# A change to a kernel

A Trainium2 kernel in Tile for eight cores. Each change is traced through the code before it is run; then its result is given, and at the end why.

## The inputs

From the reference program:

~~~python
D_MODEL = 1024
BATCH = 1
SEQ = 1024
DEPTH = 1
CHUNK = 64
Q_BLOCK = 128
MIX_WIDTH = D_MODEL
GLA_WIDTH = MIX_WIDTH // 2
DSA_WIDTH = MIX_WIDTH - GLA_WIDTH
GLA_HEADS = 4
GLA_DV = GLA_WIDTH // GLA_HEADS
GLA_DK = GLA_DV // 2
GLA_QK = GLA_HEADS * GLA_DK
GLA_LOWRANK = 16
GLA_TAU = 16.0
DSA_HEADS = 8
DSA_DH = DSA_WIDTH // DSA_HEADS
IDX_HEADS = 8
IDX_DIM = 64
TOPK_MAX = 256
D_FF = 2816
LN_EPS = 1e-5
RMS_EPS = 1e-6
DEEPNORM_ALPHA = (2.0 * DEPTH) ** 0.25
DEEPNORM_BETA = (8.0 * DEPTH) ** -0.25
IN_SPLITS = (GLA_QK, GLA_QK, GLA_WIDTH, GLA_WIDTH, GLA_LOWRANK,
             DSA_WIDTH, DSA_WIDTH, DSA_WIDTH, IDX_HEADS * IDX_DIM, IDX_DIM, IDX_HEADS)
IN_TOTAL = 2 * GLA_QK + 2 * GLA_WIDTH + GLA_LOWRANK + 3 * DSA_WIDTH + IDX_HEADS * IDX_DIM + IDX_DIM + IDX_HEADS
kernel_name = "hymba_gla_dsa_macaron_deepnorm"
_drawn_inputs = setup_float32
def setup_float32(seed: int = 0) -> dict:
    key = jax.random.key(0)
    ks = jax.random.split(key, 17)
    nrm = lambda k, shape, fan_in, gain=1.0: jax.random.normal(k, shape, jnp.float32) * (gain * fan_in ** -0.5)
    return {
        "x": jax.random.normal(ks[0], (BATCH, SEQ, D_MODEL), jnp.float32),
        "w_in": nrm(ks[1], (DEPTH, D_MODEL, IN_TOTAL), D_MODEL),
        "w_gla_a2": nrm(ks[2], (DEPTH, GLA_LOWRANK, GLA_QK), GLA_LOWRANK),
        "b_gla_a": 0.1 * jax.random.normal(ks[3], (DEPTH, GLA_QK), jnp.float32),
        "gla_norm_g": 1.0 + 0.02 * jax.random.normal(ks[4], (DEPTH, GLA_DV), jnp.float32),
        "w_out": nrm(ks[5], (DEPTH, MIX_WIDTH, D_MODEL), MIX_WIDTH, DEEPNORM_BETA),
        "ffn1_w_gu": nrm(ks[6], (DEPTH, D_MODEL, 2 * D_FF), D_MODEL),
        "ffn1_w_down": nrm(ks[7], (DEPTH, D_FF, D_MODEL), D_FF, DEEPNORM_BETA),
        "ffn2_w_gu": nrm(ks[8], (DEPTH, D_MODEL, 2 * D_FF), D_MODEL),
        "ffn2_w_down": nrm(ks[9], (DEPTH, D_FF, D_MODEL), D_FF, DEEPNORM_BETA),
        "ln1_g": 1.0 + 0.02 * jax.random.normal(ks[10], (DEPTH, D_MODEL), jnp.float32),
        "ln1_b": 0.02 * jax.random.normal(ks[11], (DEPTH, D_MODEL), jnp.float32),
        "ln2_g": 1.0 + 0.02 * jax.random.normal(ks[12], (DEPTH, D_MODEL), jnp.float32),
        "ln2_b": 0.02 * jax.random.normal(ks[13], (DEPTH, D_MODEL), jnp.float32),
        "ln3_g": 1.0 + 0.02 * jax.random.normal(ks[14], (DEPTH, D_MODEL), jnp.float32),
        "ln3_b": 0.02 * jax.random.normal(ks[15], (DEPTH, D_MODEL), jnp.float32),
    }
def setup_float32(seed=0):
    import zlib
    import numpy as np
    out = dict(_drawn_inputs(seed))
    spreads = {}
    factors = {'b_gla_a': 6.666,
     'gla_norm_g': 24.136,
     'ln2_g': 2.863,
     'ln2_b': 2.716,
     'ln3_g': 8.246,
     'ln3_b': 8.229}
    for name, (base, spread) in spreads.items():
        noise = np.random.default_rng([zlib.crc32(name.encode()), seed]).standard_normal(out[name].shape)
        drawn = base * np.exp(spread * noise) if base else spread * noise
        out[name] = __import__('jax').numpy.asarray(drawn.astype(out[name].dtype))
    for name, factor in factors.items():
        out[name] = (out[name] * factor).astype(out[name].dtype)
    return out
def setup_inputs():
    return {k: jnp.asarray(v).astype(jnp.bfloat16) for k, v in setup_float32(0).items()}
~~~

## The kernel

This version passes the check below. Parts that the changes do not touch are left out, as marked.

~~~python
import numpy as np
from concourse import mybir, bass
from concourse.libnrt import PhysicalAddress, get_dma_mask_from_physical, logical_to_physical_core_id
BF = mybir.dt.bfloat16
F16 = mybir.dt.float16
F32 = mybir.dt.float32
ALU = mybir.AluOpType
ACT = mybir.ActivationFunctionType
AX = mybir.AxisListType
ALPHA = 2.0 ** 0.25
LN_EPS = 1e-5
RMS_EPS = 1e-6
GQ, GK, GV, GG, GA = 0, 256, 512, 1024, 1536
DQ, DK, DV, IQ, IK, IW = 1552, 2064, 2576, 3088, 3600, 3664
FF = 2816
HF = FF // 2
CLAMP = 38.0
NBIS = 12
BIG = 2.0 ** 100
DEPTH = 3
SWAP_EV = (3, 5)
LAST = 0.125 / 2 ** (NBIS - 1)
def input_shard_spec():
    return {"x": (None, ("core_a", "core_b"), None)}
def target(arm, r):
    lg = arm.logical - arm.logical % 8 + r
    phys = logical_to_physical_core_id(lg, arm.node_id_4, trn_type="TRN2")
    pa = PhysicalAddress.from_phys(phys, node_id=arm.node_id_4)
    return dict(pid=pa.pnc, routing_id=pa.rid), get_dma_mask_from_physical(int(arm) % 128, phys)
def consts():
    import ml_dtypes
    bf = ml_dtypes.bfloat16
    ident = np.eye(128).astype(bf)
    tri = np.triu(np.ones((128, 128)))
    neg = np.zeros((16, 1024), np.float32)
    for c in range(16):
        neg[c, 64 * (c + 1):] = -1e20
    pref = np.zeros((8, 72), np.float32)
# ... lines 39 to 44 left out
def kernel(tc, ins, outs):
# ... lines 46 to 58 left out
    G = [list(range(8))]
    V, S, T, PL = nc.vector, nc.scalar, nc.tensor, nc.gpsimd
    pid = nc.sync.partition_id()
    h = pid % 2
    with tc.sbuf_pool(name="sb", bufs=1) as P, tc.sbuf_pool(name="wp", bufs=20) as WP, \
            tc.sbuf_pool(name="rot", bufs=2) as RP, \
            tc.manual_schedule(engines={mybir.EngineType.PE, mybir.EngineType.Activation,
                                        mybir.EngineType.DVE, mybir.EngineType.Pool}):
        pr = P.tile([128, 1024], BF, name="pr")
        ik_all = P.tile([128, 8, 128], BF, name="ik_all")
        kv_all = P.tile([128, 8, 1024], BF, name="kv_all")
        st_all = P.tile([128, 8, 130], F32, name="st_all")
        fin = P.tile([128, 8, 1024], BF, name="fin")
        PL.memset(fin[:, 1:8, :].rearrange("p a b -> p (a b)").bitcast(F32), 0.0)
        xs = P.tile([128, 2, 1024], BF, name="xs")
        nc.sync.dma_start(out=xs[:, 0, :], in_=x[0, bass.ds(h * 128, 128), :])
        ident = P.tile([128, 128], BF, name="ident")
        nc.scalar.dma_start(out=ident[:], in_=ident_d[:, :])
        lnp = P.tile([32, 128], BF, name="lnp")
        for i, nm in enumerate(["ln1_g", "ln1_b", "ln2_g", "ln2_b"]):
            nc.scalar.dma_start(out=lnp[8 * i:8 * i + 8, :], in_=ins[nm][0].rearrange("(k p) -> k p", p=128))
        chain = []
        def weight_dma(**kw):
            d = nc.sync.dma_start(**kw)
            if len(chain) >= DEPTH:
                tc.add_manual_dep(d.ins, chain[-DEPTH].ins.name,
                                  mybir.DependencyInfo(mybir.DependencyClass.Sync, mybir.DependencyReason.DATA),
                                  reason="queue depth")
            chain.append(d)
        def wtile():
            return WP.tile([128, 8, 256], BF, name="w")
        def load_cols(src, c0, n=256, dst=None, d0=0):
            t = dst if dst is not None else wtile()
            weight_dma(out=t[:, :, d0:d0 + n],
                              in_=src.rearrange("(k p) c -> p k c", p=128)[:, :, bass.ds(c0, n)])
            return t
        g1, u1 = [], []
        for j in range(5):
            g1.append(load_cols(gu1, h * HF + j * 256))
            if j == 0:
                nc.sync.dma_start(out=xs[:, 1, :], in_=x[0, bass.ds(128 - h * 128, 128), :])
# ... lines 100 to 102 left out
        last1 = t
        def load_rows(src, r0, nblk):
            t = wtile()
            v = t[:].rearrange("p k c -> p (k c)").rearrange("p (b c) -> p b c", c=1024)
            weight_dma(out=v[:, 0:nblk, :],
                              in_=src[bass.ds(r0, nblk * 128), :].rearrange("(b p) c -> p b c", p=128))
            return v
        neg = P.tile([128, 1024], BF, name="neg")
        posm = P.tile([128, 1024], BF, name="posm", tag="b3")
# ... lines 112 to 114 left out
        pref = P.tile([128, 72], F32, name="pref")
        nc.sync.dma_start(out=pref[:], in_=pref_d[bass.ds(pid, 1), :].partition_broadcast(128))
        tri = P.tile([128, 128], BF, name="tri")
        nc.sync.dma_start(out=tri[:], in_=tri_d[:, :])
        cum = P.tile([128, 128], F32, name="cum")
        nc.sync.dma_start(out=cum[:], in_=cum_d[:, :])
        a2 = P.tile([16, 256], BF, name="a2")
        nc.sync.dma_start(out=a2[:], in_=ins["w_gla_a2"][0])
        bgl = P.tile([1, 256], BF, name="bgl")
        nc.sync.dma_start(out=bgl[:], in_=ins["b_gla_a"][0:1, :])
        gng = P.tile([128, 128], BF, name="gng")
        nc.sync.dma_start(out=gng[:], in_=ins["gla_norm_g"][0:1, :].partition_broadcast(128))
        def bc_row(nm, tag, eng=nc.scalar):
            t = P.tile([128, 1024], BF, name=nm + "b", tag=tag)
            eng.dma_start(out=t[:], in_=ins[nm][0:1, :].partition_broadcast(128))
            return t
        d1 = []
        for j in range(6):
            n = 2 if j < 5 else 1
            v = load_rows(dn1, h * HF + j * 256, n)
            d1 += [v[:, i, :] for i in range(n)]
        wi = wtile()
# ... lines 137 to 139 left out
        dkw = [load_cols(w_in, DK + 256 * i) for i in range(2)]
        dvw = [load_cols(w_in, DV + 256 * i) for i in range(2)]
        dqw = [load_cols(w_in, DQ + 256 * i) for i in range(2)]
        gb1, bb1 = bc_row("ln1_g", "gb", nc.sync), bc_row("ln1_b", "bb", nc.sync)
        gqw = load_cols(w_in, GQ)
# ... lines 145 to 160 left out
        c004 = P.tile([128, 1], F32, name="c004")
        V.memset(c004[:], 0.004)
        c80 = P.tile([128, 1], F32, name="c80")
        V.memset(c80[:], 80.0)
        stepc = P.tile([128, NBIS, 2], F32, name="stepc")
# ... lines 166 to 169 left out
        ones = P.tile([1, 128], BF, name="ones")
        V.memset(ones[:], 1.0)
        epsl = P.tile([128, 1], F32, name="epsl")
        V.memset(epsl[:], LN_EPS)
        epsr = P.tile([128, 1], F32, name="epsr")
        V.memset(epsr[:], RMS_EPS)
        def bn_half(st, v, i):
            V.bn_stats(st[:, i, :], v[:, i * 512:(i + 1) * 512])
        def layer_z(st, v, nm, z):
            mv = P.tile([128, 2], F32, name="mv" + nm)
            V.bn_aggr(mv[:], st[:])
            r = P.tile([128, 1], F32, name="rstd" + nm)
            S.activation(r[:], mv[:, 1:2], ACT.Ln, bias=epsl[:])
            S.activation(r[:], r[:], ACT.Exp, scale=-0.5)
            for i in range(2):
                V.tensor_scalar(z[:, i * 512:(i + 1) * 512], v[:, i * 512:(i + 1) * 512], mv[:, 0:1], r[:],
                                op0=ALU.subtract, op1=ALU.mult)
        def to_T(PP, z, gb, dst):
            for g in range(2):
                ps = PP.tile([128, 8, 128], BF, name="tr")
                for k in range(4 * g, 4 * g + 4):
                    T.transpose(ps[:, k, :], z[:, k * 128:(k + 1) * 128], ident[:])
                for k in range(4 * g, 4 * g + 4):
                    gs, bs = gb[:, k:k + 1], gb[:, 8 + k:9 + k]
                    if not g:
                        S.activation(dst[:, k, :], ps[:, k, :], ACT.Identity, scale=gs, bias=bs)
                    else:
                        V.tensor_scalar(dst[:, k, :], ps[:, k, :], gs, bs, op0=ALU.mult, op1=ALU.add)
        cc_cm = tc.collective(replica_groups=G, shared_outs=[pr[:], ik_all[:], kv_all[:], st_all[:], fin[:]], sems=12)
        with cc_cm as cc:
            s_pr, s_ik, s_kv, s_st = cc.sems[0:4]
            s_fin = cc.sems[4:12]
            with tc.psum_pool(name="ps1", bufs=2) as PP:
                def mm():
                    return PP.tile([128, 512], F32, name="mm", bufs=6)
                xT = P.tile([128, 8, 256], BF, name="xT", tag="xT")
                for tk in range(2):
                    ps = PP.tile([128, 8, 128], BF, name="tr")
# ... lines 208 to 210 left out
                psl = PP.tile([128, 32], BF, name="psl", tag="tr")
                T.transpose(psl[:], lnp[:], ident[0:32, 0:32])
                lnT = P.tile([128, 32], F32, name="lnT")
                V.tensor_copy(lnT[:], psl[:])
                hT = P.tile([128, 11, 256], BF, name="hT", tag="hT")
                for j in range(11):
# ... lines 217 to 227 left out
                    sg = RP.tile([128, 256], BF, name="sg")
                    S.activation(sg[:], ps[:, 0:256], ACT.Silu)
                    V.tensor_tensor(hT[:, j, :], sg[:], ps[:, 256:512], op=ALU.mult)
                snd = P.tile([128, 1024], BF, name="snd", tag="b1")
                v1 = P.tile([128, 1024], F32, name="v1", tag="fA")
                bn1 = P.tile([128, 2, 6], F32, name="bn1")
                pre = P.tile([128, 1024], F32, name="pre", tag="fB")
                S.preload_act_table_set("natural_log_exp_and_others")
                for tk in (1, 0):
                    for nb in range(2):
                        sl = slice(nb * 512, (nb + 1) * 512)
                        ps = mm()
                        for k in range(11):
                            T.matmul(ps[:], hT[:, k, tk * 128:(tk + 1) * 128],
                                     d1[k][:, sl], start=(k == 0), stop=(k == 10))
                        if tk == 1:
                            S.activation(snd[:, sl], ps[:], ACT.Copy, scale=0.5)
                        else:
                            V.scalar_tensor_tensor(v1[:, sl], ps[:], 0.5, pre[:, sl], op0=ALU.mult, op1=ALU.add)
                            bn_half(bn1, v1, nb)
                    if tk == 1:
                        for arm in tc.SwitchCoreId([mybir.EngineType.Pool]):
                            r = arm.logical % 8
                            tg, m = target(arm, r ^ 1)
                            cc.remote_dma(pr[:], snd[:], remote_sem=s_pr, dma_engine_mask=m, **tg)
                            cc.wait_inc(s_pr, bin(m).count("1"), acquire=[pr[:]])
                        V.scalar_tensor_tensor(pre[:], xs[:, 0, :], ALPHA, pr[:], op0=ALU.mult, op1=ALU.add)
                z1 = P.tile([128, 1024], BF, name="z1", tag="b2")
                layer_z(bn1, v1, "1", z1)
                y1T = P.tile([128, 8, 128], BF, name="y1T", tag="yT")
                to_T(PP, z1, lnT[:, 0:16], y1T)
                def projT(ps, wt, c0, m=128, o=0):
                    for k in range(8):
                        T.matmul(ps[0:m, o:o + 128], wt[:, k, c0:c0 + m], y1T[:, k, :], start=(k == 0), stop=(k == 7))
                def projN(ps, w2):
                    for i, wt in enumerate(w2):
                        for k in range(8):
                            T.matmul(ps[:, i * 256:(i + 1) * 256], y1T[:, k, :], wt[:, k, :],
                                     start=(k == 0), stop=(k == 7))
                ikT = P.tile([128, 128], BF, name="ikT")
                ps = mm()
                projT(ps, wi, 0)
                V.tensor_copy(ikT[:], ps[:, 0:128])
                inc = cc.remote_dma_broadcast_einops(ik_all[:], ikT[:], remote_sem=s_ik, repeat="R p f -> S p R f")
                cc.wait_inc(s_ik, inc, acquire=[ik_all[:]])
                iqT = P.tile([128, 4, 128], BF, name="iqT")
                ps = mm()
                for b in range(4):
                    projT(ps, iqw[b // 2], (b % 2) * 128, 128, b * 128)
                S.activation(iqT[:].rearrange("p a b -> p (a b)"), ps[:], ACT.Copy)
                iw = P.tile([128, 8], F32, name="iw")
# ... lines 279 to 282 left out
                dg = P.tile([128, 8, 128], BF, name="dg", tag="b5")
                for hh in range(8):
                    V.tensor_scalar(dg[:, hh, :], ident[:], iw[:, hh:hh + 1], None, op0=ALU.mult)
                kv = P.tile([128, 1024], BF, name="kv")
                ps = mm()
                for b in range(4):
                    projT(ps, dkw[b // 2], (b % 2) * 128, 128, b * 128)
                V.tensor_copy(kv[:, 0:512], ps[:])
                ps = mm()
                projN(ps, dvw)
                S.activation(kv[:, 512:1024], ps[:], ACT.Copy)
                inc = cc.remote_dma_broadcast_einops(kv_all[:], kv[:], remote_sem=s_kv, repeat="R p f -> S p R f")
                cc.wait_inc(s_kv, inc, acquire=[kv_all[:]])
                ay1 = P.tile([128, 1024], BF, name="ay1")
                PL.tensor_tensor(ay1[:], z1[:], gb1[:], op=ALU.mult)
                PL.tensor_tensor(ay1[:], ay1[:], bb1[:], op=ALU.add)
                sc = [mm() for _ in range(2)]
                def score_raw(hh, nb):
                    hp = slice((hh % 2) * 64, (hh % 2) * 64 + 64)
                    ps = mm()
                    T.matmul(ps[:], iqT[hp, hh // 2, :], ik_all[hp, nb * 4:nb * 4 + 4, :], start=True, stop=True)
                    return ps
                sm = P.tile([128, 1024], F32, name="sm", tag="fA")
                junk = P.tile([128, 1024], F32, name="junk", tag="fB")
                mxx = P.tile([128, 2], F32, name="mxx")
                mnn = P.tile([128, 2], F32, name="mnn")
                scl = P.tile([128, 1], F32, name="scl")
                mid = P.tile([128, 1], F32, name="mid")
                def minmax(nb):
                    sl = slice(nb * 512, (nb + 1) * 512)
                    V.tensor_tensor_reduce(sm[:, sl], sc[nb][:], neg[:, sl], 1.0 / 0.49,
                                           mxx[:, 0:1] if nb else -3e38, op0=ALU.add, op1=ALU.max,
                                           accum_out=mxx[:, nb:nb + 1])
                    V.tensor_tensor_reduce(junk[:, sl], sc[nb][:], posm[:, sl], -1.0 / 0.49,
                                           mnn[:, 0:1] if nb else -3e38, op0=ALU.add, op1=ALU.max,
                                           accum_out=mnn[:, nb:nb + 1])
# ... lines 319 to 322 left out
                for i, (hh, nb) in enumerate(order):
# ... lines 324 to 327 left out
                    rl = RP.tile([128, 512], BF, name="rl", bufs=4)
# ... lines 329 to 337 left out
                V.reciprocal(scl[:], scl[:])
                V.scalar_tensor_tensor(mid[:], mnn[:, 1:2], scl[:], c004[:], op0=ALU.mult, op1=ALU.add)
                s16 = P.tile([128, 1024], F16, name="s16")
                S.activation(s16[:], sm[:], ACT.Relu, scale=scl[:], bias=mid[:])
                jk16 = P.tile([128, 1024], F16, name="jk16", tag="b4")
                tcur = P.tile([128, NBIS + 1], F32, name="tcur")
                tpm = P.tile([128, NBIS, 2], F32, name="tpm")
                acc = P.tile([128, NBIS], F32, name="acc")
                V.memset(tcur[:, 0:1], 0.25)
                def bisect(i):
                    V.tensor_scalar(jk16[:], s16[:], tcur[:, i:i + 1], -255.5, op0=ALU.is_ge, op1=ALU.add,
                                    accum_out=acc[:, i:i + 1])
                    V.tensor_scalar(tpm[:, i, :], stepc[:, i, :], tcur[:, i:i + 1], None, op0=ALU.add)
                    V.scalar_tensor_tensor(tcur[:, i + 1:i + 2], acc[:, i:i + 1], tpm[:, i, 0:1], tpm[:, i, 1:2],
                                           op0=ALU.min, op1=ALU.max)
                for i in range(NBIS):
                    bisect(i)
                lohi = P.tile([128, 2], F32, name="lohi")
                V.tensor_scalar(lohi[:, 0:1], tcur[:, NBIS:NBIS + 1], -LAST, 1e-4, op0=ALU.add, op1=ALU.max)
                V.tensor_scalar(lohi[:, 1:2], tcur[:, NBIS:NBIS + 1], LAST, None, op0=ALU.add)
                af = P.tile([128, NBIS], F32, name="af")
                need = P.tile([128, 1], F32, name="need")
                V.tensor_scalar(af[:], acc[:], 0.0, -2000.0, op0=ALU.is_ge, op1=ALU.mult)
                nlo = P.tile([128, 1024], BF, name="nlo", tag="b1")
                nhi = P.tile([128, 1024], BF, name="nhi", tag="b2")
# ... lines 363 to 367 left out
                sb = P.tile([128, 1024], BF, name="sb")
                V.scalar_tensor_tensor(sb[:], junk[:], need[:], nhi[:], op0=ALU.is_gt, op1=ALU.mult)
                V.tensor_tensor(sb[:], sb[:], nlo[:], op=ALU.min)
                gaT = P.tile([16, 128], BF, name="gaT")
# ... lines 372 to 374 left out
                gqk = P.tile([128, 4, 128], BF, name="gqk")
# ... lines 376 to 386 left out
                xa = P.tile([128, 256], F32, name="xa")
                ab = P.tile([128, 256], F32, name="ab")
# ... lines 389 to 392 left out
                la = P.tile([128, 256], F32, name="la")
# ... lines 394 to 396 left out
                gv = P.tile([128, 512], BF, name="gv")
# ... lines 398 to 401 left out
                bT = P.tile([128, 2, 128], F32, name="bT")
                S.activation(bT[:], psb[:, 0:256].rearrange("p (a b) -> p a b", a=2), ACT.Copy)
                stt = P.tile([128, 130], F32, name="stt")
                eq = P.tile([128, 2, 128], F32, name="eq")
                ek = P.tile([128, 2, 128], F32, name="ek")
                ekd = P.tile([128, 2, 128], BF, name="ekd")
                eqd = P.tile([128, 2, 128], BF, name="eqd")
                kd = P.tile([128, 2, 128], BF, name="kd")
                qd = P.tile([128, 2, 128], BF, name="qd")
                ke = P.tile([128, 2, 128], BF, name="ke")
                qe = P.tile([128, 2, 128], BF, name="qe")
                for p in range(2):
                    S.activation(ekd[:, p, :], bT[:, p, :], ACT.Exp, scale=-1.0, bias=bT[:, p, 127:128])
                PL.tensor_copy(stt[:, 128:130], bT[:, :, 127])
                PL.tensor_tensor(kd[:], gkT, ekd[:], op=ALU.mult)
                S.activation(eqd[:], bT[:], ACT.Exp)
                dqT = P.tile([128, 4, 128], BF, name="dqT")
                ps = mm()
                for b in range(4):
                    projT(ps, dqw[b // 2], (b % 2) * 128, 128, b * 128)
                S.activation(dqT[:].rearrange("p a b -> p (a b)"), ps[:], ACT.Copy)
                psk = PP.tile([128, 2, 128], BF, name="psk", tag="tr")
                for p in range(2):
                    T.transpose(psk[:, p, :], kd[:, p, :], ident[:])
                kdt = P.tile([128, 2, 128], BF, name="kdt")
# ... lines 427 to 435 left out
                inc = cc.remote_dma_broadcast_einops(st_all[:], stt[:], remote_sem=s_st, repeat="R p f -> S p R f")
                cc.wait_inc(s_st, inc, acquire=[st_all[:]])
                for p in range(2):
                    PL.tensor_scalar(eq[:, p, :], bT[:, p, :], bT[:, p, 63:64], CLAMP, op0=ALU.subtract, op1=ALU.min)
# ... lines 440 to 442 left out
                PL.tensor_tensor(qd[:], gqT, eqd[:], op=ALU.mult)
                PL.tensor_tensor(qe[:], gqT, eq[:], op=ALU.mult)
                PL.tensor_tensor(ke[:], gkT, ek[:], op=ALU.mult)
                ps = mm()
                projN(ps, ggw)
                gg = P.tile([128, 512], BF, name="gg")
                egg = P.tile([128, 512], F32, name="egg")
                S.activation(gg[:], ps[:], ACT.Copy)
                S.activation(egg[:], ps[:], ACT.Relu, bias=c80[:])
                S.activation(egg[:], egg[:], ACT.Exp, scale=-1.0, bias=c80[:])
                S.activation(egg[:], egg[:], ACT.Ln, bias=1.0)
                S.activation(egg[:], egg[:], ACT.Exp, scale=-1.0)
                psA = [mm() for _ in range(2)]
                for hh in range(4):
                    hp = slice((hh % 2) * 64, (hh % 2) * 64 + 64)
                    T.matmul(psA[hh % 2][:, (hh // 2) * 128:(hh // 2) * 128 + 128], ke[hp, hh // 2, :],
                             qe[hp, hh // 2, :], start=True, stop=True)
                AT = P.tile([128, 4, 128], BF, name="AT")
                for e in range(2):
                    S.activation(AT[:, 2 * e:2 * e + 2, :].rearrange("p a b -> p (a b)"), psA[e][:, 0:256], ACT.Copy)
                PL.tensor_tensor(AT[:], AT[:], tri[:].unsqueeze(1).to_broadcast([128, 4, 128]), op=ALU.mult)
                PL.tensor_tensor(egg[:], egg[:], gg[:], op=ALU.mult)
                gb2, bb2 = bc_row("ln2_g", "gb", nc.sync), bc_row("ln2_b", "bb", nc.sync)
            with tc.psum_pool(name="ps2", bufs=2, reuse_waits="tile") as PP:
                pos = []
                rs = P.tile([128, 8], F32, name="rs")
                mx8 = P.tile([128, 8], F32, name="mx8")
                sum8 = P.tile([128, 8], F32, name="sum8")
                oT = P.tile([128, 8, 128], BF, name="oT", tag="b5")
                pls, pbs, pts, trs = {}, {}, {}, {}
                def logits(hh):
                    hp = slice((hh % 2) * 64, (hh % 2) * 64 + 64)
                    bk = hh // 2
                    pl = PP.tile([128, 1024], F32, name="big")
                    for nb in range(2):
                        T.matmul(pl[:, nb * 512:(nb + 1) * 512], dqT[hp, bk, :],
                                 kv_all[hp, nb * 4:nb * 4 + 4, bk * 128:(bk + 1) * 128], start=True, stop=True)
                    pls[hh] = pl
                logits(0)
                logits(1)
                bla = P.tile([128, 2, 8], F32, name="bla")
                PL.tensor_copy(bla[:], st_all[:, :, 128:130].rearrange("p r t -> p t r"))
                Em = P.tile([128, 2, 8, 8], F32, name="Em")
                Es = P.tile([128, 2, 8], F32, name="Es")
# ... lines 487 to 494 left out
                qw = P.tile([128, 8, 2, 128], BF, name="qw", tag="xT")
                for r in range(8):
                    for p in range(2):
                        if r % 4 == 3:
                            PL.tensor_scalar(qw[:, r, p, :], qd[:, p, :], Es[:, p, r:r + 1], None, op0=ALU.mult)
                        else:
                            S.activation(qw[:, r, p, :], qd[:, p, :], ACT.Copy, scale=Es[:, p, r:r + 1])
                PL.tensor_tensor(egg[:].rearrange("p (h v) -> p h v", h=4), egg[:].rearrange("p (h v) -> p h v", h=4),
                                 gng[:].unsqueeze(1).to_broadcast([128, 4, 128]), op=ALU.mult)
                ss = P.tile([128, 4], F32, name="ss")
                og = P.tile([128, 4, 128], F32, name="og")
                oc = P.tile([128, 1024], BF, name="oc", tag="b3")
                def gla_out(e):
                    ps = PP.tile([128, 2, 128], F32, name="gl", bufs=1)
                    hp = slice(e * 64, e * 64 + 64)
                    for p in range(2):
                        T.matmul(ps[:, p, :], AT[:, 2 * e + p, :], gv[:, (2 * p + e) * 128:(2 * p + e + 1) * 128],
                                 start=True, stop=False)
                        for r in range(8):
                            T.matmul(ps[:, p, :], qw[hp, r, p, :], st_all[hp, r, p * 64:p * 64 + 64].bitcast(BF),
                                     start=False, stop=(r == 7))
                    for p in range(2):
                        S.activation(og[:, 2 * p + e, :], ps[:, p, :], ACT.Square,
                                     accum_out=ss[:, 2 * e + p:2 * e + p + 1])
                    S.activation(ss[:, 2 * e:2 * e + 2], ss[:, 2 * e:2 * e + 2], ACT.Ln, scale=1.0 / 128, bias=epsr[:])
                    S.activation(ss[:, 2 * e:2 * e + 2], ss[:, 2 * e:2 * e + 2], ACT.Exp, scale=-0.5)
                    for p in range(2):
                        S.activation(og[:, 2 * p + e, :], ps[:, p, :], ACT.Copy,
                                     scale=ss[:, 2 * e + p:2 * e + p + 1])
                    if e:
                        PL.tensor_tensor(oc[:, 0:512], og[:].rearrange("p h v -> p (h v)"), egg[:], op=ALU.mult)
                def oc_T(k0, n):
                    ps = PP.tile([128, 8, 128], BF, name="oct", tag="gl", bufs=1)
                    for k in range(n):
                        T.transpose(ps[:, k, :], oc[:, (k0 + k) * 128:(k0 + k + 1) * 128], ident[:])
                    return lambda: S.activation(oT[:, k0:k0 + n, :], ps[:, 0:n, :], ACT.Copy)
                def outproj(k):
                    for q in range(2):
                        T.matmul(pout[:, q * 512:(q + 1) * 512], oT[:, k, :], wo[k][:, q * 512:(q + 1) * 512],
                                 start=(k == 0), stop=(k == 7))
                def normalise(g):
                    V.reciprocal(rs[:, 4 * g:4 * g + 4], sum8[:, 4 * g:4 * g + 4])
                    V.tensor_tensor(oc[:, 512 + 256 * g:768 + 256 * g].rearrange("p (h d) -> p h d", h=4), pos[g][:],
                                    rs[:, 4 * g:4 * g + 4].unsqueeze(2).to_broadcast([128, 4, 64]), op=ALU.mult)
                for st in range(10):
                    if st < 8:
                        lm = P.tile([128, 1024], F32, name="lm", tag="fA" if st % 2 else "fB")
                        V.tensor_tensor_reduce(lm[:], pls[st][:], sb[:], -0.125, 3e38, op0=ALU.add, op1=ALU.min,
                                               accum_out=mx8[:, st:st + 1])
                        pb = RP.tile([128, 1024], BF, name="pb")
# ... lines 545 to 549 left out
                    if st == 7:
                        pout = PP.tile([128, 1024], F32, name="pout", tag="big")
# ... lines 552 to 554 left out
                    if 0 <= a < 8:
                        pt = PP.tile([128, 8, 128], BF, name="tr")
# ... lines 557 to 560 left out
                    if 0 <= b < 8:
                        if b % 4 == 0:
                            pos.append(PP.tile([128, 4, 64], F32, name="po", bufs=1))
                        pv = RP.tile([128, 8, 128], BF, name="pts")
# ... lines 565 to 581 left out
                    if st == 1:
                        gla_out(0)
                    if st == 2:
                        gla_out(1)
                    if st == 8:
                        outproj(3)
                        oc_T(4, 2)()
# ... lines 589 to 592 left out
                v2 = P.tile([128, 1024], F32, name="v2", tag="fA")
                bn2 = P.tile([128, 2, 6], F32, name="bn2")
# ... lines 595 to 600 left out
            with tc.psum_pool(name="ps3", bufs=2, reuse_waits="tile") as PP:
                def mm():
                    return PP.tile([128, 512], F32, name="mm3", bufs=6)
                z2 = P.tile([128, 1024], BF, name="z2", tag="b1")
                layer_z(bn2, v2, "2", z2)
                y2T = P.tile([128, 8, 128], BF, name="y2T", tag="yT")
                to_T(PP, z2, lnT[:, 16:32], y2T)
                S.preload_act_table_set("silu_and_others")
                ay2 = P.tile([128, 1024], F32, name="ay2", tag="fB")
# ... lines 610 to 612 left out
                hT2 = P.tile([128, 22, 128], BF, name="hT2", tag="hT")
                for j in range(22):
# ... lines 615 to 621 left out
                    sg = RP.tile([128, 256], BF, name="sg")
# ... lines 623 to 626 left out
                v3 = P.tile([128, 1024], F32, name="v3", tag="fA")
                bn3 = P.tile([128, 2, 6], F32, name="bn3")
# ... lines 629 to 635 left out
                z3 = P.tile([128, 1024], BF, name="z3", tag="b2")
                layer_z(bn3, v3, "3", z3)
                y3 = P.tile([128, 1024], BF, name="y3", tag="b4")
# ... lines 639 to 643 left out
                for arm in tc.SwitchCoreId([mybir.EngineType.Pool]):
# ... lines 645 to 648 left out
                    else:
                        for q in range(1, 8):
                            n = bin(target(arm, q)[1]).count("1")
                            cc.wait_inc(s_fin[q], n, acquire=[fin[:, q, :]])
        for r in range(8):
            nc.sync.dma_start(out=out[0, r * 128:(r + 1) * 128, :], in_=fin[:, r, :])
~~~

## The check

Each version is built for the chip and then run in the instruction-level simulator with its race detector on. The run must end, and the outputs must be finite and agree with the reference within bounds. A version can fail by a data race, a semaphore race, a deadlock, NaN or inf, wrong values, a read of memory that it has not written, or a refusal by the build. The simulator fills memory that was never written with NaN and refuses most reads of bytes that still belong to an earlier tile. Tile gives a tile its slot at its first write; tiles of one tag take their slots in the order in which the code first writes them, while other ready work may be reordered; a deadlock over slots is found when the kernel is built.

## Change 1, to the kernel above

~~~diff
--- before.py
+++ after.py
@@ -16,6 +16,7 @@
 HF = FF // 2
 CLAMP = 38.0
 NBIS = 12
+WARM1, WARM1B = 12, 5
 BIG = 2.0 ** 100
 DEPTH = 3
 SWAP_EV = (3, 5)
@@ -60,6 +61,7 @@
     V, S, T, PL = nc.vector, nc.scalar, nc.tensor, nc.gpsimd
     pid = nc.sync.partition_id()
     h = pid % 2
+    hpe = nc.tensor.partition_id() % 2
     with tc.sbuf_pool(name="sb", bufs=1) as P, tc.sbuf_pool(name="wp", bufs=20) as WP, \
             tc.sbuf_pool(name="rot", bufs=2) as RP, \
             tc.manual_schedule(engines={mybir.EngineType.PE, mybir.EngineType.Activation,
@@ -71,7 +73,8 @@
         fin = P.tile([128, 8, 1024], BF, name="fin")
         PL.memset(fin[:, 1:8, :].rearrange("p a b -> p (a b)").bitcast(F32), 0.0)
         xs = P.tile([128, 2, 1024], BF, name="xs")
-        nc.sync.dma_start(out=xs[:, 0, :], in_=x[0, bass.ds(h * 128, 128), :])
+        for i in range(2):
+            nc.scalar.dma_start(out=xs[:, i, :], in_=x[0, i * 128:i * 128 + 128, :])
         ident = P.tile([128, 128], BF, name="ident")
         nc.scalar.dma_start(out=ident[:], in_=ident_d[:, :])
         lnp = P.tile([32, 128], BF, name="lnp")
@@ -95,8 +98,6 @@
         g1, u1 = [], []
         for j in range(5):
             g1.append(load_cols(gu1, h * HF + j * 256))
-            if j == 0:
-                nc.sync.dma_start(out=xs[:, 1, :], in_=x[0, bass.ds(128 - h * 128, 128), :])
             u1.append(load_cols(gu1, h * HF + (FF + j * 256)))
         t = load_cols(gu1, h * HF + 1280, 128)
         load_cols(gu1, h * HF + (FF + 1280), 128, t, 128)
@@ -128,6 +129,8 @@
             t = P.tile([128, 1024], BF, name=nm + "b", tag=tag)
             eng.dma_start(out=t[:], in_=ins[nm][0:1, :].partition_broadcast(128))
             return t
+        xo = P.tile([128, 1024], BF, name="xo", tag="b4")
+        nc.sync.dma_start(out=xo[:], in_=x[0, bass.ds(h * 128, 128), :])
         d1 = []
         for j in range(6):
             n = 2 if j < 5 else 1
@@ -167,6 +170,7 @@
             st_i = 0.125 / 2 ** i
             V.memset(stepc[:, i, 0:1], st_i)
             V.memset(stepc[:, i, 1:2], -st_i)
+        wsrc = neg[:, 0:512]
         ones = P.tile([1, 128], BF, name="ones")
         V.memset(ones[:], 1.0)
         epsl = P.tile([128, 1], F32, name="epsl")
@@ -195,13 +199,18 @@
                         S.activation(dst[:, k, :], ps[:, k, :], ACT.Identity, scale=gs, bias=bs)
                     else:
                         V.tensor_scalar(dst[:, k, :], ps[:, k, :], gs, bs, op0=ALU.mult, op1=ALU.add)
-        cc_cm = tc.collective(replica_groups=G, shared_outs=[pr[:], ik_all[:], kv_all[:], st_all[:], fin[:]], sems=12)
+        cc_cm = tc.collective(replica_groups=G, shared_outs=[pr[:], ik_all[:], kv_all[:], st_all[:], fin[:]], sems=14)
         with cc_cm as cc:
-            s_pr, s_ik, s_kv, s_st = cc.sems[0:4]
+            s_ik, s_kv, s_st = cc.sems[0:3]
+            s_pr = cc.sems[12:14]
             s_fin = cc.sems[4:12]
             with tc.psum_pool(name="ps1", bufs=2) as PP:
                 def mm():
                     return PP.tile([128, 512], F32, name="mm", bufs=6)
+                def warm(n):
+                    ps = mm()
+                    for _ in range(n):
+                        T.matmul(ps[:], ident[:], wsrc, start=True, stop=True)
                 xT = P.tile([128, 8, 256], BF, name="xT", tag="xT")
                 for tk in range(2):
                     ps = PP.tile([128, 8, 128], BF, name="tr")
@@ -234,28 +243,30 @@
                 pre = P.tile([128, 1024], F32, name="pre", tag="fB")
                 S.preload_act_table_set("natural_log_exp_and_others")
                 for tk in (1, 0):
+                    off = 128 - hpe * 128 if tk else hpe * 128
                     for nb in range(2):
                         sl = slice(nb * 512, (nb + 1) * 512)
                         ps = mm()
                         for k in range(11):
-                            T.matmul(ps[:], hT[:, k, tk * 128:(tk + 1) * 128],
+                            T.matmul(ps[:], hT[:, k, bass.ds(off, 128)],
                                      d1[k][:, sl], start=(k == 0), stop=(k == 10))
                         if tk == 1:
                             S.activation(snd[:, sl], ps[:], ACT.Copy, scale=0.5)
+                            for arm in tc.SwitchCoreId([mybir.EngineType.Pool]):
+                                r = arm.logical % 8
+                                tg, m = target(arm, r ^ 1)
+                                cc.remote_dma(pr[:, sl], snd[:, sl], remote_sem=s_pr[nb], dma_engine_mask=m, **tg)
+                                cc.wait_inc(s_pr[nb], bin(m).count("1"), acquire=[pr[:, sl]])
                         else:
+                            V.scalar_tensor_tensor(pre[:, sl], xo[:, sl], ALPHA, pr[:, sl], op0=ALU.mult, op1=ALU.add)
                             V.scalar_tensor_tensor(v1[:, sl], ps[:], 0.5, pre[:, sl], op0=ALU.mult, op1=ALU.add)
                             bn_half(bn1, v1, nb)
-                    if tk == 1:
-                        for arm in tc.SwitchCoreId([mybir.EngineType.Pool]):
-                            r = arm.logical % 8
-                            tg, m = target(arm, r ^ 1)
-                            cc.remote_dma(pr[:], snd[:], remote_sem=s_pr, dma_engine_mask=m, **tg)
-                            cc.wait_inc(s_pr, bin(m).count("1"), acquire=[pr[:]])
-                        V.scalar_tensor_tensor(pre[:], xs[:, 0, :], ALPHA, pr[:], op0=ALU.mult, op1=ALU.add)
                 z1 = P.tile([128, 1024], BF, name="z1", tag="b2")
+                warm(WARM1)
                 layer_z(bn1, v1, "1", z1)
                 y1T = P.tile([128, 8, 128], BF, name="y1T", tag="yT")
                 to_T(PP, z1, lnT[:, 0:16], y1T)
+                warm(WARM1B)
                 def projT(ps, wt, c0, m=128, o=0):
                     for k in range(8):
                         T.matmul(ps[0:m, o:o + 128], wt[:, k, c0:c0 + m], y1T[:, k, :], start=(k == 0), stop=(k == 7))
@@ -283,19 +294,6 @@
                 dg = P.tile([128, 8, 128], BF, name="dg", tag="b5")
                 for hh in range(8):
                     V.tensor_scalar(dg[:, hh, :], ident[:], iw[:, hh:hh + 1], None, op0=ALU.mult)
-                kv = P.tile([128, 1024], BF, name="kv")
-                ps = mm()
-                for b in range(4):
-                    projT(ps, dkw[b // 2], (b % 2) * 128, 128, b * 128)
-                V.tensor_copy(kv[:, 0:512], ps[:])
-                ps = mm()
-                projN(ps, dvw)
-                S.activation(kv[:, 512:1024], ps[:], ACT.Copy)
-                inc = cc.remote_dma_broadcast_einops(kv_all[:], kv[:], remote_sem=s_kv, repeat="R p f -> S p R f")
-                cc.wait_inc(s_kv, inc, acquire=[kv_all[:]])
-                ay1 = P.tile([128, 1024], BF, name="ay1")
-                PL.tensor_tensor(ay1[:], z1[:], gb1[:], op=ALU.mult)
-                PL.tensor_tensor(ay1[:], ay1[:], bb1[:], op=ALU.add)
                 sc = [mm() for _ in range(2)]
                 def score_raw(hh, nb):
                     hp = slice((hh % 2) * 64, (hh % 2) * 64 + 64)
@@ -338,7 +336,9 @@
                 V.reciprocal(scl[:], scl[:])
                 V.scalar_tensor_tensor(mid[:], mnn[:, 1:2], scl[:], c004[:], op0=ALU.mult, op1=ALU.add)
                 s16 = P.tile([128, 1024], F16, name="s16")
-                S.activation(s16[:], sm[:], ACT.Relu, scale=scl[:], bias=mid[:])
+                S.activation(s16[:, 0:512], sm[:, 0:512], ACT.Relu, scale=scl[:], bias=mid[:])
+                V.tensor_scalar(sm[:, 512:1024], sm[:, 512:1024], scl[:], mid[:], op0=ALU.mult, op1=ALU.add)
+                V.tensor_scalar(s16[:, 512:1024], sm[:, 512:1024], 0.0, None, op0=ALU.max)
                 jk16 = P.tile([128, 1024], F16, name="jk16", tag="b4")
                 tcur = P.tile([128, NBIS + 1], F32, name="tcur")
                 tpm = P.tile([128, NBIS, 2], F32, name="tpm")
@@ -415,11 +415,6 @@
                 PL.tensor_copy(stt[:, 128:130], bT[:, :, 127])
                 PL.tensor_tensor(kd[:], gkT, ekd[:], op=ALU.mult)
                 S.activation(eqd[:], bT[:], ACT.Exp)
-                dqT = P.tile([128, 4, 128], BF, name="dqT")
-                ps = mm()
-                for b in range(4):
-                    projT(ps, dqw[b // 2], (b % 2) * 128, 128, b * 128)
-                S.activation(dqT[:].rearrange("p a b -> p (a b)"), ps[:], ACT.Copy)
                 psk = PP.tile([128, 2, 128], BF, name="psk", tag="tr")
                 for p in range(2):
                     T.transpose(psk[:, p, :], kd[:, p, :], ident[:])
@@ -443,6 +438,49 @@
                 PL.tensor_tensor(qd[:], gqT, eqd[:], op=ALU.mult)
                 PL.tensor_tensor(qe[:], gqT, eq[:], op=ALU.mult)
                 PL.tensor_tensor(ke[:], gkT, ek[:], op=ALU.mult)
+                psA = [mm() for _ in range(2)]
+                for hh in range(4):
+                    hp = slice((hh % 2) * 64, (hh % 2) * 64 + 64)
+                    T.matmul(psA[hh % 2][:, (hh // 2) * 128:(hh // 2) * 128 + 128], ke[hp, hh // 2, :],
+                             qe[hp, hh // 2, :], start=True, stop=True)
+                AT = P.tile([128, 4, 128], BF, name="AT")
+                for e in range(2):
+                    S.activation(AT[:, 2 * e:2 * e + 2, :].rearrange("p a b -> p (a b)"), psA[e][:, 0:256], ACT.Copy)
+                kv = P.tile([128, 1024], BF, name="kv")
+                ps = mm()
+                for b in range(4):
+                    projT(ps, dkw[b // 2], (b % 2) * 128, 128, b * 128)
+                V.tensor_copy(kv[:, 0:512], ps[:])
+                ps = mm()
+                projN(ps, dvw)
+                S.activation(kv[:, 512:1024], ps[:], ACT.Copy)
+                inc = cc.remote_dma_broadcast_einops(kv_all[:], kv[:], remote_sem=s_kv, repeat="R p f -> S p R f")
+                cc.wait_inc(s_kv, inc, acquire=[kv_all[:]])
+                PL.tensor_tensor(AT[:], AT[:], tri[:].unsqueeze(1).to_broadcast([128, 4, 128]), op=ALU.mult)
+                bla = P.tile([128, 2, 8], F32, name="bla")
+                PL.tensor_copy(bla[:], st_all[:, :, 128:130].rearrange("p r t -> p t r"))
+                Em = P.tile([128, 2, 8, 8], F32, name="Em")
+                Es = P.tile([128, 2, 8], F32, name="Es")
+                for p in range(2):
+                    PL.tensor_tensor(Em[:, p], bla[:, p].unsqueeze(1).to_broadcast([128, 8, 8]),
+                                     pref[:, 0:64].rearrange("p (a b) -> p a b", a=8), op=ALU.mult)
+                for w in (4, 2, 1):
+                    PL.tensor_tensor(Em[:, :, :, 0:w], Em[:, :, :, 0:w], Em[:, :, :, w:2 * w], op=ALU.add)
+                S.activation(Es[:], Em[:, :, :, 0], ACT.Exp)
+                for p in range(2):
+                    PL.tensor_tensor(Es[:, p, :], Es[:, p, :], pref[:, 64:72], op=ALU.mult)
+                qw = P.tile([128, 8, 2, 128], BF, name="qw", tag="xT")
+                for r in range(8):
+                    for p in range(2):
+                        if r % 4 == 3:
+                            PL.tensor_scalar(qw[:, r, p, :], qd[:, p, :], Es[:, p, r:r + 1], None, op0=ALU.mult)
+                        else:
+                            S.activation(qw[:, r, p, :], qd[:, p, :], ACT.Copy, scale=Es[:, p, r:r + 1])
+                dqT = P.tile([128, 4, 128], BF, name="dqT")
+                ps = mm()
+                for b in range(4):
+                    projT(ps, dqw[b // 2], (b % 2) * 128, 128, b * 128)
+                S.activation(dqT[:].rearrange("p a b -> p (a b)"), ps[:], ACT.Copy)
                 ps = mm()
                 projN(ps, ggw)
                 gg = P.tile([128, 512], BF, name="gg")
@@ -452,16 +490,36 @@
                 S.activation(egg[:], egg[:], ACT.Exp, scale=-1.0, bias=c80[:])
                 S.activation(egg[:], egg[:], ACT.Ln, bias=1.0)
                 S.activation(egg[:], egg[:], ACT.Exp, scale=-1.0)
-                psA = [mm() for _ in range(2)]
-                for hh in range(4):
-                    hp = slice((hh % 2) * 64, (hh % 2) * 64 + 64)
-                    T.matmul(psA[hh % 2][:, (hh // 2) * 128:(hh // 2) * 128 + 128], ke[hp, hh // 2, :],
-                             qe[hp, hh // 2, :], start=True, stop=True)
-                AT = P.tile([128, 4, 128], BF, name="AT")
+                PL.tensor_tensor(egg[:], egg[:], gg[:], op=ALU.mult)
+                PL.tensor_tensor(egg[:].rearrange("p (h v) -> p h v", h=4), egg[:].rearrange("p (h v) -> p h v", h=4),
+                                 gng[:].unsqueeze(1).to_broadcast([128, 4, 128]), op=ALU.mult)
+                ss = P.tile([128, 4], F32, name="ss")
+                og = P.tile([128, 4, 128], F32, name="og")
+                oc = P.tile([128, 1024], BF, name="oc", tag="b3")
+                pso = [mm() for _ in range(2)]
                 for e in range(2):
-                    S.activation(AT[:, 2 * e:2 * e + 2, :].rearrange("p a b -> p (a b)"), psA[e][:, 0:256], ACT.Copy)
-                PL.tensor_tensor(AT[:], AT[:], tri[:].unsqueeze(1).to_broadcast([128, 4, 128]), op=ALU.mult)
-                PL.tensor_tensor(egg[:], egg[:], gg[:], op=ALU.mult)
+                    hp = slice(e * 64, e * 64 + 64)
+                    for p in range(2):
+                        po = pso[e][:, p * 128:(p + 1) * 128]
+                        T.matmul(po, AT[:, 2 * e + p, :], gv[:, (2 * p + e) * 128:(2 * p + e + 1) * 128],
+                                 start=True, stop=False)
+                        for r in range(8):
+                            T.matmul(po, qw[hp, r, p, :], st_all[hp, r, p * 64:p * 64 + 64].bitcast(BF),
+                                     start=False, stop=(r == 7))
+                for e in range(2):
+                    for p in range(2):
+                        S.activation(og[:, 2 * p + e, :], pso[e][:, p * 128:(p + 1) * 128], ACT.Square,
+                                     accum_out=ss[:, 2 * e + p:2 * e + p + 1])
+                S.activation(ss[:], ss[:], ACT.Ln, scale=1.0 / 128, bias=epsr[:])
+                S.activation(ss[:], ss[:], ACT.Exp, scale=-0.5)
+                for e in range(2):
+                    for p in range(2):
+                        S.activation(og[:, 2 * p + e, :], pso[e][:, p * 128:(p + 1) * 128], ACT.Copy,
+                                     scale=ss[:, 2 * e + p:2 * e + p + 1])
+                PL.tensor_tensor(oc[:, 0:512], og[:].rearrange("p h v -> p (h v)"), egg[:], op=ALU.mult)
+                ay1 = P.tile([128, 1024], BF, name="ay1")
+                PL.tensor_tensor(ay1[:], z1[:], gb1[:], op=ALU.mult)
+                PL.tensor_tensor(ay1[:], ay1[:], bb1[:], op=ALU.add)
                 gb2, bb2 = bc_row("ln2_g", "gb", nc.sync), bc_row("ln2_b", "bb", nc.sync)
             with tc.psum_pool(name="ps2", bufs=2, reuse_waits="tile") as PP:
                 pos = []
@@ -480,49 +538,6 @@
                     pls[hh] = pl
                 logits(0)
                 logits(1)
-                bla = P.tile([128, 2, 8], F32, name="bla")
-                PL.tensor_copy(bla[:], st_all[:, :, 128:130].rearrange("p r t -> p t r"))
-                Em = P.tile([128, 2, 8, 8], F32, name="Em")
-                Es = P.tile([128, 2, 8], F32, name="Es")
-                for p in range(2):
-                    PL.tensor_tensor(Em[:, p], bla[:, p].unsqueeze(1).to_broadcast([128, 8, 8]),
-                                     pref[:, 0:64].rearrange("p (a b) -> p a b", a=8), op=ALU.mult)
-                for w in (4, 2, 1):
-                    PL.tensor_tensor(Em[:, :, :, 0:w], Em[:, :, :, 0:w], Em[:, :, :, w:2 * w], op=ALU.add)
-                S.activation(Es[:], Em[:, :, :, 0], ACT.Exp)
-                for p in range(2):
-                    PL.tensor_tensor(Es[:, p, :], Es[:, p, :], pref[:, 64:72], op=ALU.mult)
-                qw = P.tile([128, 8, 2, 128], BF, name="qw", tag="xT")
-                for r in range(8):
-                    for p in range(2):
-                        if r % 4 == 3:
-                            PL.tensor_scalar(qw[:, r, p, :], qd[:, p, :], Es[:, p, r:r + 1], None, op0=ALU.mult)
-                        else:
-                            S.activation(qw[:, r, p, :], qd[:, p, :], ACT.Copy, scale=Es[:, p, r:r + 1])
-                PL.tensor_tensor(egg[:].rearrange("p (h v) -> p h v", h=4), egg[:].rearrange("p (h v) -> p h v", h=4),
-                                 gng[:].unsqueeze(1).to_broadcast([128, 4, 128]), op=ALU.mult)
-                ss = P.tile([128, 4], F32, name="ss")
-                og = P.tile([128, 4, 128], F32, name="og")
-                oc = P.tile([128, 1024], BF, name="oc", tag="b3")
-                def gla_out(e):
-                    ps = PP.tile([128, 2, 128], F32, name="gl", bufs=1)
-                    hp = slice(e * 64, e * 64 + 64)
-                    for p in range(2):
-                        T.matmul(ps[:, p, :], AT[:, 2 * e + p, :], gv[:, (2 * p + e) * 128:(2 * p + e + 1) * 128],
-                                 start=True, stop=False)
-                        for r in range(8):
-                            T.matmul(ps[:, p, :], qw[hp, r, p, :], st_all[hp, r, p * 64:p * 64 + 64].bitcast(BF),
-                                     start=False, stop=(r == 7))
-                    for p in range(2):
-                        S.activation(og[:, 2 * p + e, :], ps[:, p, :], ACT.Square,
-                                     accum_out=ss[:, 2 * e + p:2 * e + p + 1])
-                    S.activation(ss[:, 2 * e:2 * e + 2], ss[:, 2 * e:2 * e + 2], ACT.Ln, scale=1.0 / 128, bias=epsr[:])
-                    S.activation(ss[:, 2 * e:2 * e + 2], ss[:, 2 * e:2 * e + 2], ACT.Exp, scale=-0.5)
-                    for p in range(2):
-                        S.activation(og[:, 2 * p + e, :], ps[:, p, :], ACT.Copy,
-                                     scale=ss[:, 2 * e + p:2 * e + p + 1])
-                    if e:
-                        PL.tensor_tensor(oc[:, 0:512], og[:].rearrange("p h v -> p (h v)"), egg[:], op=ALU.mult)
                 def oc_T(k0, n):
                     ps = PP.tile([128, 8, 128], BF, name="oct", tag="gl", bufs=1)
                     for k in range(n):
@@ -579,10 +594,6 @@
                             pass
                     if st == 6:
                         normalise(0)
-                    if st == 1:
-                        gla_out(0)
-                    if st == 2:
-                        gla_out(1)
                     if st == 8:
                         outproj(3)
                         oc_T(4, 2)()
~~~

### Trace

1. The hunks, in the diff's order.
 - `WARM1, WARM1B = 12, 5` and `hpe`: constants and a PE-side parity value.
 - `xs` loads: both 128-row halves in absolute order, on the scalar queue. The two parity-ordered sync loads go.
 - `xo`: new [128,1024] BF tile, tag `b4`, holding the core's own rows.
 - `wsrc = neg[:, 0:512]`: a view, with no new bytes.
 - Collective: `sems=14`. `s_ik, s_kv, s_st` are sems 0 to 2, `s_fin` 4 to 11 and `s_pr` 12 and 13.
 - `warm(n)`: takes one `mm` bank and issues n matmuls.
 - FFN1 down: dynamic `off` into `hT`; exchange and `pre` split into 512-column halves.
 - `warm(WARM1)`, `warm(WARM1B)`: before `layer_z` and after `to_T`.
 - `kv` projection, its broadcast and `ay1` (reads `z1`, tag `b2`) leave their early place.
 - `s16`: second half on the Vector engine, overwriting `sm[:, 512:1024]`.
 - `dqT` leaves its place.
 - After `ke`: `psA`, `AT`, `kv`, the broadcast, the `bla`/`Em`/`Es`/`qw` chain, then `dqT`.
 - After `egg`: GLA output in two `mm` banks, `oc` (tag `b3`), then `ay1`.
 - `ps2`: the GLA code and the two `gla_out` calls go.

2. Do `xs` and `off` still pick the right tokens? For parity 0, `tk == 1` gives `off = 128`, the partner's rows, and `tk == 0` gives 0. For parity 1 the offsets are 0 and 128. `xs` is now in absolute order, so if the left-out transposes keep slot `tk` at columns `tk*128`, both cores send the partner's half. The offset moves only along the free dimension, 128 elements of 2 bytes, so it is element aligned. `xo` loads `h * 128`, the own rows, as `pre` needs.

3. Can the split exchange hang or race? Pool sends half 0, waits on `s_pr[0]`, sends half 1, waits on `s_pr[1]`. The partner does the same, and each core's half-0 send precedes its half-0 wait. Each semaphore has one sender and one expected count, `bin(m).count("1")`. `pre[:, sl]` reads exactly the slice named in `acquire=[pr[:, sl]]`. The index ranges 0:3, 4:12 and 12:14 are disjoint.

4. Is `xo` safe in tag `b4`? Its last reader is `V.scalar_tensor_tensor(pre[:, sl], xo[:, sl], ...)` at `tk == 0`. `jk16`, the next tile of that tag, is written in `bisect`, later on the same Vector queue, and `y3` comes later still. Each tile's readers precede its successor's first write.

5. Are the warm matmuls legal? The output is 512 fp32, one 2 KiB bank, from `ident` and 512 bf16 columns of `neg`. A value of -1e20 through the identity stays finite. `neg` is filled in left-out lines and `minmax` also reads it. The result has no reader, so the bank's release needs only the matmuls.

6. Does overwriting `sm` matter? Both scalars are F32 [128,1] and the operation is in place element by element. A masked entry is near -2e20; times `scl` it stays negative and finite for any reasonable range, and the maximum with 0 gives 0, as Relu did. Whether lines 363-367 read `sm` is left out. `lohi` is in the units of `s16`, and the printed `sb` lines use `junk`, `need`, `nhi` and `nlo`.

7. What waits go with the moved `ay1`? Tag `b2` sits in pool `P` with `bufs=1`. Its tiles are `z1 = P.tile(..., tag="b2")`, then `nhi = P.tile(..., tag="b2")`, then `z3`. Before the change `ay1` read `z1` ahead of `nhi` in the code. Now `PL.tensor_tensor(ay1[:], z1[:], gb1[:], op=ALU.mult)` stands after the whole GLA output, far below `nhi`. The slot passes to `nhi` only when every accessor of `z1` is done, and that Pool read is one. So the first write of `nhi` waits for `ay1`.

8. Can `ay1` run before `nhi` is written? Pool is under `tc.manual_schedule`, as are PE, Activation and DVE, so its instructions stay in code order. In front of `ay1` on Pool stand `cc.remote_dma_broadcast_einops(kv_all[:], kv[:], ...)`, its `wait_inc`, the `AT` mask and the product into `oc`. The broadcast reads `kv`, whose first half is written by `V.tensor_copy(kv[:, 0:512], ps[:])`.

9. Where is that copy on the Vector queue? It follows `V.scalar_tensor_tensor(sb[:], junk[:], need[:], nhi[:], ...)`, which reads `nhi`. The left-out lines 363-367 hold the write of `nhi`, but whichever engine performs it, the printed `sb` instruction cannot start without it. DVE is under `tc.manual_schedule` too, so the copy into `kv` stays behind `sb`.

10. Closing the ring: `nhi` waits for `z1` to be released; `z1` waits for `ay1` on Pool; `ay1` stands behind the `kv` broadcast; the broadcast waits for the Vector copy into `kv`; that copy stands behind `sb`, which waits for `nhi`. Each edge is a slot release, a data dependence or a fixed queue order, and none depends on timing. Could another slot break it? `b2` has only one, and `z1` is not copied elsewhere.

11. Remaining places. `oc` in `b3` follows `posm`, last read in `minmax`, so that reuse is ordered. `qw` in tag `xT` is 8×2×128×2 = 4096 bytes, the size of `xT`, which only FFN1 reads. Weight slots: `dkw` and `dqw` are released later, but counting the visible loads as 20 tiles up to about `iqw`, a tile twenty places later belongs to the second FFN, so no earlier consumer needs those slots. `pso` puts two closed-in-turn groups at columns 0:128 and 128:256 of one bank; the second group's first matmul starts after the first group has ended.

12. Weighing: the new arithmetic, exchange and PSUM use trace clean on the printed lines. The moved `ay1` reads `z1` after its single slot is due to `nhi`, and the order of Pool and Vector makes a cycle on every schedule. A stale read of `z1` is not the expected form, because the slot is held until that read finishes. The forecast is a deadlock over slots, probably found while the kernel is built.

Verdict before the run: it deadlocks (chance of passing: 3 in 100).

### Result

The version deadlocked.

~~~text
concourse.bass_interp.DeadlockException: Deadlock detected!
Tile ln2_gb_3285 (needed by I-3286, InstDMACopy from kernel.py::130) is waiting for a slot of tag 'gb' of pool 'sb' (bufs=1); all of that tag's slots are held by ln1_gb_198.
Tile ln2_bb_3287 (needed by I-3288, InstDMACopy from kernel.py::130) is waiting for a slot of tag 'bb' of pool 'sb' (bufs=1); all of that tag's slots are held by ln1_bb_200.
Tile nhi_2948 (needed by I-2950, InstTensorScalarPtr from kernel.py::364) is waiting for a slot of tag 'b2' of pool 'sb' (bufs=1); all of that tag's slots are held by z1_2687.
Tile w_254 (needed by I-255, InstDMACopy from kernel.py::85) is waiting for a slot of tag 'w' (without tag= or offset=, a tile's tag is its name) of pool 'wp' (bufs=20); all of that tag's slots are held by w_214, w_216, w_218, w_220, w_222, w_224, w_226, w_228, w_230, w_232, w_234, w_236, w_238, w_240, w_242, w_244, w_246, w_248, w_250, w_252.
If the tiles on a line above must be live at the same time, raise bufs= for their tag or give some of them another tag.
Core 0, ins I-257, InstDMACopy from kernel.py::85 deadlocked waiting for instruction I-255, InstDMACopy from kernel.py::85 to start in instruction I-257
Core 0, ins I-259, InstDMACopy from kernel.py::85 deadlocked waiting for instruction I-257, InstDMACopy from kernel.py::85 to start in instruction I-259
Core 0, ins I-267, InstDMACopy from kernel.py::85 deadlocked waiting for instruction I-265, InstDMACopy from kernels/tile_own_cfc6fbe9
~~~

## Trying a fix

Step 10 found this ring. The message shows its slot edge: `nhi_2948`, needed by I-2950 at line 364, waits for tag 'b2' (`bufs=1`), held by `z1_2687`. The 'gb' and 'bb' lines follow from the same late `ay1` pair. The repair restores only that pair's place before the scores.

~~~diff
--- before.py
+++ after.py
@@ -295,4 +295,7 @@
                 for hh in range(8):
                     V.tensor_scalar(dg[:, hh, :], ident[:], iw[:, hh:hh + 1], None, op0=ALU.mult)
+                ay1 = P.tile([128, 1024], BF, name="ay1")
+                PL.tensor_tensor(ay1[:], z1[:], gb1[:], op=ALU.mult)
+                PL.tensor_tensor(ay1[:], ay1[:], bb1[:], op=ALU.add)
                 sc = [mm() for _ in range(2)]
                 def score_raw(hh, nb):
@@ -518,7 +521,4 @@
                                      scale=ss[:, 2 * e + p:2 * e + p + 1])
                 PL.tensor_tensor(oc[:, 0:512], og[:].rearrange("p h v -> p (h v)"), egg[:], op=ALU.mult)
-                ay1 = P.tile([128, 1024], BF, name="ay1")
-                PL.tensor_tensor(ay1[:], z1[:], gb1[:], op=ALU.mult)
-                PL.tensor_tensor(ay1[:], ay1[:], bb1[:], op=ALU.add)
                 gb2, bb2 = bc_row("ln2_g", "gb", nc.sync), bc_row("ln2_b", "bb", nc.sync)
             with tc.psum_pool(name="ps2", bufs=2, reuse_waits="tile") as PP:
~~~

Pool reaches `ay1` with only `z1`, `gb1` and `bb1` needed, so `z1` is released before `nhi` and neither Pool nor Vector waits on the other in a ring. `ay1` has its own tag, so the space total stays. The later `kv` broadcast and GLA output keep their new place. What remains is the risk of a fault the deadlock hid: the dynamic `off`, the split exchange, or a left-out reader of `sm`. These weigh less than the clean trace. Chance of passing: 82 in 100.

The patched version passed the check.

The run confirms that the earlier `ay1` pair breaks the ring; it tests no hunk alone, and the patched version was not run on a chip. The patch cures the fault for the check and gives up only the late place of `ay1`. The forecast's "with only `z1`, `gb1` and `bb1` needed" leaves out the Pool work ahead: the `ikT` broadcast needs `ikT`, but not `nhi`. Directly behind that broadcast is another place.

## Why change 1 failed

The deciding rule comes from the message and the code: a single slot passes on only after the old tile's last reader, and the engines in `tc.manual_schedule` keep code order. Before the change, `ay1` also stood behind the `kv` broadcast, but both came ahead of the scores and of `nhi`, so nothing in front of the read needed work queued behind `nhi`.

The message's `w` line is likely a consequence: the held tiles' ids come after those of `ln1_gb` and `ln1_bb`, with room between for the GLA projection loads, so they are likely output and second-FFN weights whose users never start.

On a chip. The build stops while the instructions are being ordered, so no program exists and nothing reaches a chip.

The trace in hindsight. The forecast was right. Steps 7 to 10 decided it, with one slip in step 8.

Step 3 is false in "waits on `s_pr[0]`, sends half 1, waits on `s_pr[1]`": `cc.wait_inc` here executes nothing and holds no engine; later accesses of `pr[:, sl]` wait.

Step 8 is false in listing "its `wait_inc`" among what stands in front of `ay1` on Pool. The broadcast itself, which needs `kv`, is enough.

Step 9 left open which engine writes `nhi`, and the argument does not need it.

Step 11's count of 20 tiles, 5+5+1+6+1+2, rests on an unprinted `iqw` load. Step 2 rests on left-out transposes. The patched version passed, so the check found no second fault.

To carry over. When a read of a single-slot tile is moved down, find the next tile of its tag and check whether anything ahead of the moved read, on its fixed-order engine, needs, directly or through other engines, that next tile or work queued behind its first write or readers.
